# A change to a kernel

A Trainium2 kernel in raw Bass. Each change is traced through the code before it is run; then its result is given, and at the end why.

## The inputs

From the reference program:

~~~python
D_MODEL = 1024
BATCH = 1
SEQ = 128
DEPTH = 2
DEC_BATCH = 1
DEC_SEQ = 256
PAST_LEN = 128
GRID_W = 64
HEAD_DIM = 64
N_Q_HEADS = 8
N_KV_HEADS = 2
GROUP = N_Q_HEADS // N_KV_HEADS
ATT_W = N_Q_HEADS * HEAD_DIM
KV_W = N_KV_HEADS * HEAD_DIM
N_FREQ = HEAD_DIM // 4
ROPE_THETA = 10000.0
CONV_W = 512
POOL_W = 512
POOL_SIZES = (2, 4, 8, 16)
POOL_GROUPS = 4
POOL_GC = POOL_W // POOL_GROUPS
N_BRANCH = 4
BRANCH_W = 512
D_FF = -(-(8 * D_MODEL) // (3 * 256)) * 256
BLOCK = 128
WINDOW = 128
EPS = 1e-6
NEG = -1e30
kernel_name = "hybrid_diffusion_prefix_trunk_step"
_drawn_inputs = setup_inputs
def setup_inputs(seed: int = 0) -> dict:
    key = jax.random.key(seed)
    ks = jax.random.split(key, 32)
    n = lambda k, s, sc: jax.random.normal(k, s, jnp.float32) * sc
    n_in = 2 * ATT_W + 4 * KV_W + 3 * CONV_W + POOL_W + N_BRANCH * D_MODEL
    cshape = (DEC_BATCH, DEPTH, PAST_LEN, N_KV_HEADS, HEAD_DIM)
    return {
        'x_prompt': n(ks[0], (BATCH, SEQ, D_MODEL), 1.0),
        'x_sample': n(ks[1], (DEC_BATCH, DEC_SEQ, D_MODEL), 1.0),
        'cache_k_attn': n(ks[2], cshape, 1.0),
        'cache_v_attn': n(ks[3], cshape, 1.0),
        'cache_k_win': n(ks[4], cshape, 1.0),
        'cache_v_win': n(ks[5], cshape, 1.0),
        'c': n(ks[6], (DEC_BATCH, D_MODEL), 1.0),
        'c_ctx': n(ks[7], (D_MODEL,), 1.0),
        'w_mod': n(ks[8], (DEPTH, D_MODEL, 6 * D_MODEL), 0.5 * D_MODEL ** -0.5),
        'b_mod': n(ks[9], (DEPTH, 6 * D_MODEL), 0.01),
        'g_mix': 1.0 + n(ks[10], (DEPTH, D_MODEL), 0.02),
        'g_ffn': 1.0 + n(ks[11], (DEPTH, D_MODEL), 0.02),
        'w_in': n(ks[12], (DEPTH, D_MODEL, n_in), D_MODEL ** -0.5),
        'gq_attn': 1.0 + n(ks[13], (DEPTH, HEAD_DIM), 0.02),
        'gk_attn': 1.0 + n(ks[14], (DEPTH, HEAD_DIM), 0.02),
        'gq_win': 1.0 + n(ks[15], (DEPTH, HEAD_DIM), 0.02),
        'gk_win': 1.0 + n(ks[16], (DEPTH, HEAD_DIM), 0.02),
        'sink_win': n(ks[17], (DEPTH, N_Q_HEADS), 0.5),
        'conv_w': n(ks[18], (DEPTH, 3, CONV_W), 3 ** -0.5),
        'pool_w': n(ks[19], (DEPTH, POOL_GROUPS, POOL_GC, POOL_GC), POOL_GC ** -0.5),
        'pool_scale': 1.0 + n(ks[20], (DEPTH, POOL_W), 0.1),
        'w_branch': n(ks[21], (DEPTH, N_BRANCH, BRANCH_W, D_MODEL), BRANCH_W ** -0.5),
        'w_out': n(ks[22], (DEPTH, D_MODEL, D_MODEL), D_MODEL ** -0.5),
        'w_gate_up': n(ks[23], (DEPTH, D_MODEL, 2 * D_FF), D_MODEL ** -0.5),
        'w_down': n(ks[24], (DEPTH, D_FF, D_MODEL), D_FF ** -0.5),
    }
def setup_inputs(seed=0):
    import zlib
    import numpy as np
    out = dict(_drawn_inputs(seed))
    spreads = {}
    factors = {'cache_k_attn': 6.536,
     'cache_v_attn': 5.238,
     'cache_k_win': 5.266,
     'cache_v_win': 4.307,
     'b_mod': 3.164,
     'g_mix': 2.835,
     'g_ffn': 7.342,
     'gq_attn': 8.0,
     'gk_attn': 2.848,
     'gq_win': 8.0,
     'gk_win': 2.725,
     'sink_win': 8.0,
     'pool_scale': 2.87}
    for name, (base, spread) in spreads.items():
        noise = np.random.default_rng([zlib.crc32(name.encode()), seed]).standard_normal(out[name].shape)
        drawn = base * np.exp(spread * noise) if base else spread * noise
        out[name] = __import__('jax').numpy.asarray(drawn.astype(out[name].dtype))
    for name, factor in factors.items():
        out[name] = (out[name] * factor).astype(out[name].dtype)
    return out
~~~

## The kernel

This version passes the check below. Parts that the changes do not touch are left out, as marked.

~~~python
from contextlib import ExitStack
import numpy as np
import concourse.bass as bass
import concourse.mybir as mybir
P = 128
F32 = mybir.dt.float32
F32R = mybir.dt.float32r
ALU = mybir.AluOpType
ACT = mybir.ActivationFunctionType
AXX = mybir.AxisListType.X
DEPTH = 2
D = 1024
DC = D // P
T_LAT, T_CTX = 256, 128
T = T_LAT + T_CTX
TT = T // P
PAST = 128
HD = 64
# ... lines 19 to 23 left out
CW = 512
CC = CW // P
# ... lines 26 to 28 left out
EPS = 1e-6
NEG = -1e30
SCALE = HD ** -0.5
# ... lines 32 to 37 left out
RING = 4
# ... lines 39 to 76 left out
def plan():
    units, slab_of = [], []
    def add(kind, indices, K, slab):
# ... lines 80 to 89 left out
        for kind, c0 in (("u", C_U), ("gb", C_GB), ("gc", C_GC), ("pv", C_PV)):
# ... lines 91 to 102 left out
    for s in range(4):
        k0 = 0
        for q, K in enumerate((6, 6, 5, 5)):
            add("down", (2 * s, 2 * s + 1), K, ("down", s, k0, K))
            for u in units[-2:]:
                u.update(k0=k0, first=q == 0, last=q == 3)
            k0 += K
    base = {}
    for n, u in enumerate(units):
        base.setdefault(u["kind"], n)
    U = len(units)
# ... lines 114 to 134 stand in the diff
        if k % 2 == 0:
            j = k // 2
            now += [("probsT", j - 1)] if 0 < j <= 24 else []
            now += [("scores", j)] if j < 24 else []
        else:
            j = (k - 1) // 2
            now += [("attn", j - 1)] if j >= 1 else []
            now += [("scale", j)] if j < 24 else []
        steps.append(now)
    n_attn = range(P0, base["gate"] + 32)
    weight = sum(units[n]["K"] for n in n_attn)
# ... lines 146 to 153 left out
    for x, at in enumerate((3, 5, 8, 10, 12, 14)):
# ... lines 155 to 166 left out
UNITS, SLABS, HOOKS, BASE, LAST_UNIT = plan()
U, S = len(UNITS), len(SLABS)
# ... lines 169 to 173 left out
    def __init__(self, sem, per_layer, before=0, step=1):
        self.sem, self.per_layer, self.before, self.step = sem, per_layer, before, step
    def __call__(self, l, k):
        return self.sem, (l * self.per_layer + (k + self.before + 1)) * self.step
class Steps:
    def __init__(self, sem, sizes, name):
        self.sem, self.sizes, self.name = sem, sizes, name
        self.offset, self.n, self.marks = 0, 0, []
    def made(self, instruction):
        instruction.then_inc(self.sem, 1)
        self.n += 1
        return self.sem, self.offset + self.n
# ... lines 186 to 193 left out
def program(nc, io, sizes):
    with ExitStack() as ctx:
        base = (nc.sbuf_base + 63) // 64 * 64
        top = base
        def place(name, shape, dt=F32, at=None):
            nonlocal top
            size = 4 * int(np.prod(shape[1:]))
            size = (size + 31) // 32 * 32
            if at is None:
                at, top = top, top + size
            place.end = at + size
            return nc.alloc_sbuf_tensor_at(name, shape, dt, offset=at)
# ... lines 206 to 211 left out
        G = top
        f_hi = place("f_hi", [P, FC, T], F32R)
        f_lo = place("f_lo", [P, FC, T], F32R)
        br_hi = place("br_hi", [P, 16, T], F32R, at=G)
        br_lo = place("br_lo", [P, 16, T], F32R, at=G + 16 * T * 4)
        Z = G + 2 * 16 * T * 4
        merged = place("merged", [P, DC, T], at=Z)
        gate_t = place("gate_t", [P, 4, T], at=Z + DC * T * 4)
        assert place.end <= top
        Q1, Q2 = G + 8 * T * 4, G + 24 * T * 4
        q_sq = place("q_sq", [P, 2, T], at=Q1)
        q_raw = place("q_raw", [P, 3, T], at=place.end)
        q_rot = place("q_rot", [P, T_LAT], at=place.end)
        pw = place("pw", [P, CC, P], at=place.end)
        assert place.end <= Q1 + 8 * T * 4
        v_t = place("v_t", [P, 2, T], at=Q2)
        q_mix = place("q_mix", [P, 2, T], at=place.end)
        k_past = place("k_past", [P, 2, KVW], at=place.end)
        k_out = place("k_out", [P, 2, KVW], at=place.end)
# ... lines 231 to 243 stand in the diff
        tok = place("tok", [P, TT, D], at=G)
        vec_raw = place("vec_raw", [NV, DEPTH, P], at=G + TT * D * 4)
        c_raw = place("c_raw", [2 * DC, P], at=place.end)
        start_w = place("start_w", [P, 4, SLAB], at=place.end)
        assert place.end <= Z
# ... lines 249 to 251 left out
        x_acc = place("x_acc", [P, T], at=place.end)
        keys = place("keys", [P, 2, PAST + T])
        vals = place("vals", [P, 2, 1 + TT, KVW])
        A0 = top
        prob = place("prob", [P, 2, 2, PAST + T_LAT])
# ... lines 257 to 261 left out
        ff_f = place("ff_f", [P, 2, T], at=place.end)
        assert place.end <= top
# ... lines 264 to 270 left out
        mod_row = place("mod_row", [P, 2, 2 * P])
        sink = place("sink", [P, DEPTH, NQ])
# ... lines 273 to 281 stand in the diff
        def psum(name, shape):
            return ctx.enter_context(nc.psum_tensor(name, shape, F32))
        bank = psum("bank", [P, RING, 512])
        sc = psum("sc", [P, 2, 512])
        tr = psum("tr", [P, 2, 512])
        def signal(name, per_layer, before=0, step=1):
            return Signal(ctx.enter_context(nc.semaphore(name)), per_layer, before, step)
        slab_in = [signal(f"slab_in{s}", S // RING, step=32) for s in range(RING)]
        start_in = [signal(f"start_in{s}", 0, step=32) for s in range(6)]
        mod_in = [signal(f"mod_in{s}", (10, 6)[s], step=32) for s in range(2)]
        next_in = signal("next_in", 8, step=32)
        unit_done = signal("unit_done", U, before=RING)
# ... lines 294 to 300 stand in the diff
        scores = signal("scores", 24)
        probs_turned = signal("probs_turned", 24)
# ... lines 303 to 307 left out
        pooled = signal("pooled", 4)
# ... lines 309 to 332 left out
        lo_ready = signal("lo_ready", U, before=8)
        vec_ready = signal("vec_ready", 1)
        x_ms_ready = signal("x_ms_ready", 2)
        x_normed = signal("x_normed", 16)
# ... lines 337 to 343 stand in the diff
        attn_ready = signal("attn_ready", 24)
        mod_ready = signal("mod_ready", 16)
        next_ready = signal("next_ready", 8, before=8)
        gain_ready = signal("gain_ready", 2)
        conv_ready = signal("conv_ready", 4)
        conv_split = signal("conv_split", 4)
        pool_ready = signal("pool_ready", 4)
        pool_split = signal("pool_split", 4)
# ... lines 352 to 358 left out
        dve_step = ctx.enter_context(nc.semaphore("dve_step"))
        x_rs_ready = signal("x_rs_ready", 2)
        q_rs_ready = signal("q_rs_ready", 10)
        x_summed = signal("x_summed", 16, before=8)
        pads_zeroed = signal("pads_zeroed", 2)
        pool_step = ctx.enter_context(nc.semaphore("pool_step"))
# ... lines 365 to 373 left out
        def load_vector(engine, k):
            rows = [
                (V_BMOD, 48, io["b_mod"]), (V_GMIX, 8, io["g_mix"]), (V_GFFN, 8, io["g_ffn"]),
                (V_CONV, 12, io["conv_w"]), (V_PSC, 4, io["pool_scale"]),
            ]
            if k < 5:
                r, n, src = rows[k]
                src = src.rearrange("l a (k p) -> (a k) l p", p=P) if k == 3 else src.rearrange("l (k p) -> k l p", p=P)
                engine.dma_start(vec_raw[r:r + n, :, :], src).then_inc(vectors_in.sem, 16)
            elif k < 9:
                g = k - 5
                src = io[("gq_attn", "gk_attn", "gq_win", "gk_win")[g]].unsqueeze(1).unsqueeze(0)
                engine.dma_start(vec_raw[V_GAIN + g:V_GAIN + g + 1, :, :].rearrange("a l (r c) -> a l r c", r=2),
                                 src.broadcast_to([1, DEPTH, 2, HD])).then_inc(vectors_in.sem, 16)
            else:
                src = io["sink_win"].rearrange("l h -> (l h)").unsqueeze(0)
                engine.dma_start(sink[:, :, :].rearrange("p l h -> p (l h)"), src.broadcast_to([P, DEPTH * NQ]))\
                    .then_inc(vectors_in.sem, 16)
# ... lines 392 to 397 left out
        def run_hooks(engine, l, n, it, hook, takes):
            hooks = HOOKS[n]
# ... lines 400 to 407 left out
        def load_mod(engine, w, l, columns, done):
            src = io["w_mod"][l].rearrange("(k p) c -> p k c", p=P)
            to = w.rearrange("p (k c) -> p k c", k=DC)
            for k in (slice(4, 8), slice(0, 4)):
                engine.dma_start(to[:, k, :], src[:, k, columns]).then_inc(done, 16)
# ... lines 413 to 421 left out
        def _(sp):
            def slab(l, s, it=0, per=0):
                slot = s % RING
                before, wrap = (s - RING) % S, U if s < RING else 0
                sp.wait_ge(*lo_ready(l, LAST_UNIT[before] - wrap + it * (2 * per)))
                dst, done = raw[:, slot, :], slab_in[slot].sem
                def load(to, rows):
                    sp.dma_start(to, rows).then_inc(done, 16)
                def columns(w, c0, n=256, K=DC, r0=0):
                    to = dst[:, 0:K * n].rearrange("p (k c) -> p k c", k=K)
# ... lines 432 to 435 left out
                if what[0] == "in":
                    c0 = bass.ds(what[1] + it * (2 * D), 256) if per else what[1]
                    w = io["w_in"][l].rearrange("(k p) c -> p k c", p=P)
                    to = dst.rearrange("p (k c) -> p k c", k=DC)
# ... lines 440 to 442 left out
                elif what[0] == "pair":
                    w = io["w_in"][l].rearrange("(k p) c -> p k c", p=P)
                    to = dst.rearrange("p (k g c) -> p k g c", k=DC, g=2)
                    for g in (1, 0):
                        load(to[:, :, g, :], w[:, :, what[1] + 256 * g:what[1] + 256 * g + P])
                elif what[0] in ("branch", "heads"):
                    _, branch, c0 = what
                    to = dst[:, 0:4 * 256].rearrange("p (k c) -> p k c", k=4)
# ... lines 451 to 461 left out
                elif what[0] == "gu":
                    w = io["w_gate_up"][l].rearrange("(k p) c -> p k c", p=P)
                    to = dst.rearrange("p (k c) -> p k c", k=DC)
# ... lines 465 to 482 left out
            with sp.Fori(0, DEPTH) as l:
                for s in range(0, a0):
                    if s == stores:
                        for m, name in enumerate(("attn", "win")):
# ... lines 487 to 489 left out
                            sp.dma_start(io["v_" + name][0, l].rearrange("t h c -> t (h c)"), vals[:, m, TT, :]).then_inc(kv_stored.sem, 16)
# ... lines 491 to 501 left out
            for t in range(TT):
                sp.wait_ge(*evicted(0, 2 * DEPTH + 2 * t + 1))
                to = io["y_sample"][0, P * t:P * t + P, :] if t < 2 else io["y_prompt"][0]
                sp.dma_start(to, tok[:, t, :]).then_inc(y_stored.sem, 16)
            sp.wait_ge(*kv_stored(DEPTH - 1, 0))
            sp.wait_ge(*y_stored(0, TT - 1))
        @block.tensor
        def _(pe):
            def parts(n, k):
                K = UNITS[n]["K"]
# ... lines 512 to 535 left out
            def unit(l, n, it=0, per=0):
                u = UNITS[n]
                pe.wait_ge(*lo_ready(l, n + it * per))
                first, last = u.get("first", True), u.get("last", True)
# ... lines 540 to 543 left out
            def three_units(l, n, chunk_ready):
                for m in range(n, n + 3):
                    pe.wait_ge(*lo_ready(l, m))
# ... lines 547 to 575 left out
            reader = {}
            def claim(b):
                if reader.get(b):
                    pe.wait_ge(*reader[b])
            def hook(l, what, i, it):
                if what == "mod":
# ... lines 582 to 587 left out
                    mod_matmul(sc[:, slot, :], mod_w[:, slot, :], mod_sum.sem)
                elif what == "sel":
                    pe.wait_ge(*mod_row_ready(l, mod_index(i, it)))
                    mod_select(sc[:, i % 2, :], mod_row[:, i % 2, :], mod_col.sem)
# ... lines 592 to 598 left out
                elif what == "stat":
                    pe.wait_ge(*q_copied(l, i))
                    claim(1)
                    pe.matmul(tr[:, 1, 0:T_LAT], const[:, K_PERM:K_PERM + P], q_raw[:, i % 3, LAT], start=True, stop=True)
                    for t in range(TT):
                        ins = pe.matmul(tr[:, 1, T_LAT + 2 * t:T_LAT + 2 * t + 2], q_sq[:, i % 2, P * t:P * t + P],
                                        const[:, K_HEAD:K_HEAD + 2], start=True, stop=True)
                    ins.then_inc(q_stat.sem, 1)
                    reader[1] = q_mixed(l, i)
                elif what == "rnorm":
                    pe.wait_ge(*q_rs_ready(l, i))
                    claim(0)
                    for t in range(TT):
# ... lines 612 to 620 stand in the diff
                    for t in range(TT):
                        ins = pe.transpose(tr[:, 0, P * t:P * t + P], v_t[:, i, P * t:P * t + P], ident)
# ... lines 623 to 629 stand in the diff
                elif what == "cache":
                    pe.wait_ge(*past_in(l, 0))
                    claim(1)
                    pe.transpose(tr[:, 1, 0:P], k_past[:, i, :], ident).then_inc(past_turned.sem, 1)
# ... lines 634 to 640 stand in the diff
                    ks = slice(0, PAST + T_LAT) if t < 2 else slice(PAST + T_LAT, PAST + T)
                    for g in range(2):
                        a = slice(64 * g, 64 * g + 64)
                        ins = pe.matmul(sc[:, g, 0:ks.stop - ks.start], q[a, 4 * m + c, P * t:P * t + P], keys[a, m, ks],
# ... lines 645 to 655 left out
                elif what == "attn":
# ... lines 657 to 661 left out
                    reader[0] = attn_ready(l, i)
                    tiles = (0, 1, 2) if t < 2 else (3,)
                    for b, v in enumerate(tiles):
                        for g in range(2):
                            ins = pe.matmul(tr[64 * g:64 * g + 64, 0, 384:512], vals[:, m, v, 64 * g:64 * g + 64],
                                            prob_t[:, i % 2, g, b, :], start=b == 0, stop=v == tiles[-1])
                    ins.then_inc(attn_out.sem, 1)
# ... lines 669 to 675 stand in the diff
                    ins.then_inc(pooled.sem, 1)
            def after(l, n, it=0):
                run_hooks(pe, l, n, it, hook, ("mod_next", "sel_next"))
            pe.nop().then_inc(unit_done.sem, RING)
            pe.wait_ge(*loaded(0, 2))
            pe.transpose(tr[:, 1, 0:2 * DC], c_raw[:, :], const[0:2 * DC, K_ID:K_ID + 2 * DC]).then_inc(turned.sem, 1)
            pe.wait_ge(*tok_in(0, TT - 1))
            for k in range(DC):
                if k >= RING:
                    pe.wait_ge(*x_ready(0, k - RING - 8))
                for t in range(TT):
# ... lines 687 to 689 left out
            for l in range(DEPTH):
                if l:
                    pe.wait_ge(*evicted(0, 2 * l - 1))
                pe.transpose(tr[:, 0, P * l:P * l + NV], vec_raw[:, l, :], const[0:NV, K_ID:K_ID + NV]).then_inc(turned.sem, 1)
# ... lines 694 to 708 left out
            with pe.Fori(0, DEPTH) as l:
                reader.clear()
# ... lines 711 to 716 left out
                for n in range(3, N_AC):
                    if n == N_G + 4:
# ... lines 719 to 726 stand in the diff
                    for n in range(N_AC, N_AC + 16):
                        if n == N_AC + 4:
# ... lines 729 to 744 left out
                for n in range(N_D, U):
                    if n < N_D + 8 and n % 2 == 0:
                        pe.wait_ge(*ff_split(l, UNITS[n]["k0"] + UNITS[n]["K"] - 1))
                    unit(l, n)
            pe.wait_ge(*x_ready(DEPTH - 1, 15))
            for k in range(2 * TT):
                if k >= RING:
                    pe.wait_ge(*evicted(0, 2 * DEPTH + (k - RING)))
# ... lines 753 to 757 left out
        def _(act):
            def split(l, n, it=0, per=0, spi=0):
                u = UNITS[n]
                s = u["slab"]
                act.wait_ge(*slab_in[s % RING](l, s // RING + it * (spi // RING)))
                act.wait_ge(*unit_done(l, n - RING + it * per))
                to, src = weights_of(n, w_hi)
                act.copy(to, src).then_inc(hi_ready.sem, 1)
            def post(l, n, it=0, per=0):
# ... lines 767 to 782 left out
                act.wait_ge(*unit_done(l, n + it * per))
                if kind == "norm":
# ... lines 785 to 787 left out
                    if i >= 3:
                        act.wait_ge(*q_mixed(l, i - 3))
# ... lines 790 to 792 left out
                elif kind == "u":
                    act.copy(cu[:, i % 2, :], ps).then_inc(conv_in.sem, 1)
                elif kind == "gb":
                    act.copy(cgb[:, i % 2, :], ps).then_inc(conv_in.sem, 1)
                elif kind == "pv":
                    if i == 0:
                        act.wait_ge(*pads_zeroed(l, 1))
                    if i >= 2:
                        act.wait_ge(*pooled(l, i - 2))
                    act.copy(pin[:, i % 2, 16:16 + T_LAT], ps[:, LAT])
# ... lines 803 to 809 stand in the diff
            def square(l, k):
                act.wait_ge(*x_ready(l, k))
                act.wait_ge(*x_summed(l, k - 2))
                act.activation(x_sq[:, k % 2, :], x[:, k % 8, :], ACT.Square).then_inc(x_squared.sem, 1)
            def hook(l, what, i, it):
# ... lines 815 to 822 left out
                elif what == "mod":
# ... lines 824 to 827 left out
                    act.copy(mod_row[:, i % 2, :], sc[:, i % 2, 0:2 * P]).then_inc(mod_row_ready.sem, 1)
# ... lines 829 to 839 left out
                elif what == "kout":
                    act.wait_ge(*k_turned(l, i))
                    act.copy(k_out[:, i, :], tr[:, 1, 0:P]).then_inc(k_out_ready.sem, 1)
                elif what == "cache":
                    act.wait_ge(*past_turned(l, i))
                    act.copy(keys[:, i, 0:PAST], tr[:, 1, 0:P]).then_inc(past_ready.sem, 1)
                elif what == "scores":
                    act.wait_ge(*max_ready(l, i))
# ... lines 848 to 855 stand in the diff
                        act.activation(s_se, s_sd, ACT.Exp).then_inc(sink_exp.sem, 1)
                elif what == "probsT":
# ... lines 858 to 861 left out
                    act.copy(prob_t[:, i % 2, :, 0:nb, :], tr[:, :, 0:P * nb].rearrange("p g (b q) -> p g b q", b=nb))\
                        .then_inc(probs_t_ready.sem, 1)
                elif what == "attn":
                    m, c, t = i // 12, i % 12 // 3, i % 3
                    act.wait_ge(*attn_out(l, i))
                    act.copy(br_hi[:, 8 + 4 * m + c, P * t:P * t + P], tr[:, 0, 384:512]).then_inc(attn_hi.sem, 1)
                elif what == "conv":
                    act.wait_ge(*conv_ready(l, i))
                    act.copy(br_hi[:, i, LAT], cy[:, i % 2, 0:T_LAT])
                    act.copy(br_hi[:, i, CTX], cy[:, i % 2, T_LAT + 1:T + 1]).then_inc(conv_hi.sem, 1)
# ... lines 872 to 878 stand in the diff
                def round_chunk(d):
                    act.wait_ge(*h_full(l, 8 * which + d))
                    act.copy(h_hi[:, d, :], nf[:, d % 4, :]).then_inc(h_hi_ready.sem, 1)
                act.wait_ge(*gain_ready(l, which))
                for d in range(DC):
# ... lines 884 to 886 left out
                    for c, part in enumerate((LAT, CTX)):
                        ins = act.activation(nf[:, d % 4, part], nx[:, d % 4, part], ACT.Identity,
                                             scale=gain[:, which, d, c:c + 1], bias=modc[:, shift + d, c:c + 1])
# ... lines 890 to 893 left out
            def slot(l, n, it=0, per=0, spi=0, ahead=True):
                run_hooks(act, l, n, it, hook, ("load_next", "mod_next"))
                if ahead:
                    split(l, n + LOOKAHEAD, it, per, spi)
                post(l, n, it, per)
# ... lines 899 to 904 stand in the diff
            for k in range(DC):
                act.wait_ge(*x_ready(0, k - 8))
# ... lines 907 to 914 left out
            with act.Fori(0, DEPTH) as l:
# ... lines 916 to 923 left out
                for d in range(DC):
                    act.wait_ge(*merge_done(l, 24 + d))
                    act.mul(br_hi[:, d, :], merged[:, d, :], 0.5).then_inc(merged_hi.sem, 1)
# ... lines 927 to 937 left out
        def _(dve):
            chain = Steps(dve_step, sizes, "dve")
            def split(l, n, it=0, per=0):
                dve.wait_ge(*hi_ready(l, n + it * per))
                to, src = weights_of(n, w_lo)
                hi, _ = weights_of(n, w_hi)
                dve.tensor_tensor(to, src, hi.bitcast(F32), ALU.subtract).then_inc(lo_ready.sem, 1)
            def lo_part(to, x_, hi, scale=None):
                if scale is None:
                    return dve.tensor_tensor(to, x_, hi.bitcast(F32), ALU.subtract)
                return dve.scalar_tensor_tensor(to, x_, scale, hi.bitcast(F32), ALU.mult, ALU.subtract)
# ... lines 949 to 956 left out
            def before_split(l, n, it, per):
                u = UNITS[n]
                kind, i = u["kind"], u["i"]
                ps = bank[:, n % RING, 0:T]
                if kind == "out":
                    dve.wait_ge(*unit_done(l, n))
                    residual(l, n, i)
                elif kind == "down" and u["last"]:
                    dve.wait_ge(*unit_done(l, n))
                    residual(l, n, 8 + i)
                elif kind == "b":
                    dve.wait_ge(*unit_done(l, n + it * per))
                    dve.wait_ge(*ff_made[i % 2])
                    dve.tensor_tensor(ff_f[:, i % 2, :], ff_s[:, i % 2, :], ps, ALU.mult).then_inc(ff_prod.sem, 1)
                elif kind == "gc":
                    dve.wait_ge(*unit_done(l, n))
                    dve.wait_ge(*conv_in(l, 4 * (i // 2) + 3))
                    if i == 0:
                        dve.wait_ge(*pads_zeroed(l, 1))
                    dve.tensor_tensor(cz[:, 1:1 + T_LAT], cu[:, i % 2, LAT], ps[:, LAT], ALU.mult)
                    made["z"] = chain.made(dve.tensor_tensor(cz[:, 2 + T_LAT:2 + T], cu[:, i % 2, CTX], ps[:, CTX], ALU.mult))
                elif kind == "proj":
                    b, d = i // 8, i % 8
                    dve.wait_ge(*unit_done(l, n + it * per))
                    dve.wait_ge(*gate_ready(l, i + it * 8))
                    t = gate_t[:, d % 4, :]
                    if b == 0:
                        dve.scalar_tensor_tensor(merged[:, d, :], t, 1.0, ps, ALU.add, ALU.mult).then_inc(merge_done.sem, 1)
                    else:
                        made["t"] = chain.made(dve.scalar_tensor_tensor(t, t, 1.0, ps, ALU.add, ALU.mult))
            def after_split(l, n, it, per):
# ... lines 988 to 1000 left out
                elif kind == "gc":
                    y, n1 = cy[:, i % 2, :], ZL - 2
                    tap = [vec[:, V_CONV + 4 * r + i:V_CONV + 4 * r + i + 1] for r in range(3)]
                    dve.wait_ge(*made["z"])
# ... lines 1005 to 1014 left out
                    dve.tensor_tensor(y[:, T_LAT + 1:T + 1], y[:, T_LAT + 1:T + 1], cgb[:, i % 2, CTX], ALU.mult)\
                        .then_inc(conv_ready.sem, 1)
# ... lines 1017 to 1038 left out
                elif kind == "proj" and i >= 8:
                    d = i % 8
                    dve.wait_ge(*made["t"])
                    m = merged[:, d, :]
                    dve.tensor_tensor(m, m, gate_t[:, d % 4, :], ALU.add).then_inc(merge_done.sem, 1)
            def mod_columns(c, src, b, done):
                dve.tensor_tensor(modc[:, c, :], src.rearrange("p (y c) -> p y c", c=2),
                                  b.unsqueeze(2).broadcast_to([P, 2, 2]), ALU.add).then_inc(done, 1)
            def hook(l, what, i, it):
                if what == "sel":
                    dve.wait_ge(*mod_col(l, mod_index(i, it)))
                    c = 16 + 2 * i + it * 12 if i < 12 else 40 + it * 2
                    mod_columns(bass.ds(c, 2), sc[:, i % 2, 0:4], vec[:, bass.ds(c, 2)], mod_ready.sem)
# ... lines 1052 to 1056 left out
                elif what == "stat":
                    g = i if i < 2 else (i - 2) // 4
                    gi = V_GAIN + (2 * g + 1 if i < 2 else 2 * g)
                    own, other = vec[:, gi:gi + 1], vec[:, gi + 4:gi + 5]
# ... lines 1061 to 1068 stand in the diff
                                                             const[:, K_COS:K_COS + T_LAT], ALU.mult, ALU.mult))
                    s2 = chain.made(dve.tensor_scalar(mix[:, CTX], q_raw[:, i % 3, CTX], own, None, ALU.mult))
# ... lines 1071 to 1080 stand in the diff
                        .then_inc(v_ready.sem, 1)
                elif what == "scores":
                    m, t = i // 12, i % 3
                    nk = PAST + T_LAT if t < 2 else T_CTX
                    dve.wait_ge(*scores(l, i))
                    if m == 1 and t < 2:
                        at = PAST + P * (1 - t)
                        blk = sc[:, :, at:at + P]
                        mask = const[:, K_MASK + P * t:K_MASK + P * t + P].unsqueeze(1).broadcast_to([P, 2, P])
                        s = chain.made(dve.tensor_tensor(blk, blk, mask, ALU.add))
# ... lines 1091 to 1103 stand in the diff
                    nk = PAST + T_LAT if i % 3 < 2 else T_CTX
                    dve.wait_ge(*exps(l, i))
                    total = s_sum[i % 2]
                    if i >= 12:
                        dve.wait_ge(*sink_exp(l, i - 12))
                        s = chain.made(dve.tensor_tensor(total, total, s_se, ALU.add))
                        dve.wait_ge(*s)
                    s = chain.made(dve.reciprocal(s_r, total))
                    dve.wait_ge(*s)
                    for g in range(2):
                        v = prob[:, i % 2, g, 0:nk]
                        ins = dve.tensor_scalar(v, v, s_r[:, g:g + 1], None, ALU.mult)
                    ins.then_inc(probs_ready.sem, 1)
                elif what == "attn":
# ... lines 1118 to 1122 left out
                    lo_part(br_lo[:, 8 + 4 * m + c, part], tr[:, 0, 384:512], br_hi[:, 8 + 4 * m + c, part])\
                        .then_inc(attn_ready.sem, 1)
                elif what == "conv":
                    dve.wait_ge(*conv_hi(l, i))
                    lo_part(br_lo[:, i, LAT], cy[:, i % 2, 0:T_LAT], br_hi[:, i, LAT])
                    lo_part(br_lo[:, i, CTX], cy[:, i % 2, T_LAT + 1:T + 1], br_hi[:, i, CTX]).then_inc(conv_split.sem, 1)
# ... lines 1129 to 1135 stand in the diff
                dve.tensor_scalar(x_ms, tr[:, 0, 0:TT], EPS, None, ALU.add).then_inc(x_ms_ready.sem, 1)
            def norm(l, which):
                sc_, g_ = (M_SC1, M_SC2)[which], (V_GMIX, V_GFFN)[which]
                dve.wait_ge(*(next_ready(l, -1) if which == 0 else mod_ready(l, 11)))
                dve.scalar_tensor_tensor(gain[:, which, :, :], modc[:, sc_:sc_ + 8, :], 1.0,
                                         vec[:, g_:g_ + 8].unsqueeze(2).broadcast_to([P, DC, 2]), ALU.add, ALU.mult)\
                    .then_inc(gain_ready.sem, 1)
                def low(d):
                    dve.wait_ge(*h_hi_ready(l, 8 * which + d))
                    lo_part(h_lo[:, d, :], nf[:, d % 4, :], h_hi[:, d, :]).then_inc(h_ready.sem, 1)
                dve.wait_ge(*x_bcast(l, which))
                for d in range(DC):
                    if d >= 4:
                        dve.wait_ge(*h_full(l, 8 * which + d - 4))
                    dve.tensor_tensor(nx[:, d % 4, :], x[:, d, :], tr[:, 0, 0:T], ALU.mult).then_inc(x_normed.sem, 1)
                    if d >= 2:
                        low(d - 2)
                low(DC - 2)
# ... lines 1154 to 1162 stand in the diff
            s = chain.made(dve.memset(cond[:, :, :], 0.0))
            dve.wait_ge(*cond_tanh(0, 1))
            s = chain.made(dve.scalar_tensor_tensor(cond_t[:, 0, :], cond_t[:, 0, :], 1.0, cond_t[:, 1, :], ALU.add, ALU.mult))
            dve.wait_ge(*s)
            for c in range(2):
                dve.tensor_scalar(cond[:, :, c], cond_t[:, 0, DC * c:DC * c + DC], 0.5, None, ALU.mult)\
                    .then_inc(cond_ready.sem, 1)
            for k in range(DC):
                dve.wait_ge(*turned(0, 1 + k))
                dve.tensor_copy(x[:, k, :], bank[:, k % RING, 0:T]).then_inc(x_ready.sem, 1)
            for l in range(DEPTH):
                dve.wait_ge(*turned(0, 1 + DC + 2 * l))
                dve.tensor_copy(vec_all[:, l, 0:NV], tr[:, 0, P * l:P * l + NV]).then_inc(evicted.sem, 1)
                dve.wait_ge(*turned(0, 2 + DC + 2 * l))
                dve.tensor_copy(vec_all[:, l, NV:NVX], tr[:, 0, 256 + 4 * l:256 + 4 * l + 4]).then_inc(evicted.sem, 1)
# ... lines 1178 to 1182 left out
            with dve.Fori(0, DEPTH) as l:
# ... lines 1184 to 1200 left out
                for d in range(DC):
                    dve.wait_ge(*merged_hi(l, d))
                    lo_part(br_lo[:, d, :], merged[:, d, :], br_hi[:, d, :], 0.5).then_inc(merged_split.sem, 1)
# ... lines 1204 to 1222 left out
        def _(pool):
            chain = Steps(pool_step, sizes, "pool")
            def add_square(l, k):
# ... lines 1226 to 1228 left out
                if k % 8 == 1:
                    pool.tensor_tensor(x_acc[:, :], x_sq[:, 0, :], x_sq[:, 1, :], ALU.add).then_inc(x_summed.sem, 2)
                    return
                pool.wait_ge(*x_summed(l, k - 1))
                pool.tensor_tensor(x_acc[:, :], x_acc[:, :], x_sq[:, k % 2, :], ALU.add).then_inc(x_summed.sem, 1)
# ... lines 1234 to 1241 stand in the diff
            with pool.Fori(0, DEPTH) as l:
                rms(l, 0)
# ... lines 1244 to 1247 left out
                    pool.dma_start(vals[:, m, 0, :], io["cache_v_" + name][0, l].rearrange("t h c -> t (h c)"))\
                        .then_inc(vals_in.sem, 16)
# ... lines 1250 to 1258 stand in the diff
                        pool.memset(pin[:, :, :], 0.0).then_inc(pads_zeroed.sem, 1)
                for k in range(8):
# ... lines 1261 to 1264 left out
SHAPES_OUT = {
    "y_prompt": (1, T_CTX, D), "y_sample": (1, T_LAT, D),
# ... lines 1267 to 1269 left out
def build(make, shapes, sizes):
    nc = make()
    io = {n: nc.dram_tensor(f"in_{n}", s, F32, kind="ExternalInput").ap() for n, s in shapes.items()}
    io |= {n: nc.dram_tensor(f"out_{n}", s, F32, kind="ExternalOutput").ap() for n, s in SHAPES_OUT.items()}
# ... lines 1274 to 1288 left out
~~~

## The check

Each version is built for the chip and then run in the instruction-level simulator with its race detector on. The run must end, and the outputs must be finite and agree with the reference within bounds. A version can fail by a data race, a semaphore race, a deadlock, NaN or inf, wrong values, a read of memory that it has not written, or a refusal by the build. The simulator fills memory that was never written with NaN and refuses most reads of bytes that still belong to an earlier tile.

## Change 1, to the kernel above

~~~diff
--- before.py
+++ after.py
@@ -114,21 +114,22 @@
     hooks = [[] for _ in range(U)]
     for n, u in enumerate(units[:12]):
         if u["kind"] == "norm":
-            hooks[n + 2].append(("rnorm", u["i"]))
+            if u["i"] < 2:
+                hooks[n + 2].append(("rnorm", u["i"]))
             hooks[n + 1].append(("stat", u["i"]))
         else:
             hooks[n + 1].append(("vt", u["i"]))
-    hooks[4].append(("kout", 0))
-    hooks[6].append(("kout", 1))
-    hooks[7].append(("cache", 0))
-    hooks[9].append(("cache", 1))
+    hooks[4].insert(0, ("kout", 0))
+    hooks[6].insert(0, ("kout", 1))
+    hooks[7].insert(0, ("cache", 0))
+    hooks[9].insert(0, ("cache", 1))
     P0, G0 = base["u"], base["gate"]
     for n in range(P0, G0):
         if units[n]["kind"] == "gc":
             hooks[n + 1].append(("conv", units[n]["i"]))
         if units[n]["kind"] == "pv":
-            hooks[n + 1].append(("pool", units[n]["i"]))
-            hooks[n + 2].append(("poolsplit", units[n]["i"]))
+            hooks[n + 3].append(("pool", units[n]["i"]))
+            hooks[n + 4].append(("poolsplit", units[n]["i"]))
     steps = []
     for k in range(50):
         now = []
@@ -231,13 +232,13 @@
         assert place.end <= Q2 + 8 * T * 4
         ZL = 1 + T_LAT + 1 + T_CTX + 1
         PL = 16 + T_LAT + 16 + T_CTX + 16
-        cu = place("cu", [P, 2, T], at=Z)
-        cgb = place("cgb", [P, 2, T], at=place.end)
+        pin = place("pin", [P, 2, PL], at=Z)
+        ps_a = place("ps_a", [P, PL], at=place.end)
+        ps_b = place("ps_b", [P, PL], at=place.end)
         cz = place("cz", [P, ZL], at=place.end)
         cy = place("cy", [P, 2, ZL - 1], at=place.end)
-        pin = place("pin", [P, 2, PL], at=place.end)
-        ps_a = place("ps_a", [P, PL], at=place.end)
-        ps_b = place("ps_b", [P, PL], at=place.end)
+        cu = place("cu", [P, 2, T], at=place.end)
+        cgb = place("cgb", [P, 2, T], at=place.end)
         assert place.end <= top, (place.end, top)
         nx = place("nx", [P, 4, T], at=Z)
         nf = place("nf", [P, 4, T], at=place.end)
@@ -273,9 +274,10 @@
         nsink = place("nsink", [P, NQ])
         st = place("st", [P, 64])
         exponent = place("exponent", [P, 1])
+        q_rs = place("q_rs", [P, 10, 2 * TT])
         assert top <= nc.sbuf_usable_end, (top, nc.sbuf_usable_end)
         x_ms, x_rs = st[:, 0:3], st[:, 4:7]
-        q_ms, q_rs = [st[:, 8 + 8 * i:14 + 8 * i] for i in range(2)], [st[:, 24 + 8 * i:30 + 8 * i] for i in range(2)]
+        q_ms = [st[:, 8 + 8 * i:14 + 8 * i] for i in range(2)]
         s_max, s_nm, s_sum = st[:, 40:42], [st[:, 42 + 2 * i:44 + 2 * i] for i in range(2)], [st[:, 46 + 2 * i:48 + 2 * i] for i in range(2)]
         s_sd, s_se, s_r = st[:, 50:52], st[:, 52:54], st[:, 54:56]
         ident = const[:, K_ID:K_ID + P]
@@ -294,7 +296,7 @@
         x_stat = signal("x_stat", 2)
         x_bcast = signal("x_bcast", 2)
         q_stat = signal("q_stat", 10)
-        q_bcast = signal("q_bcast", 10)
+        q_bcast = signal("q_bcast", 2)
         v_turned = signal("v_turned", 2)
         k_turned = signal("k_turned", 2)
         past_turned = signal("past_turned", 2)
@@ -337,7 +339,7 @@
         h_ready = signal("h_ready", 16)
         q_ms_ready = signal("q_ms_ready", 10)
         q_mixed = signal("q_mixed", 10)
-        qk_ready = signal("qk_ready", 10)
+        k_ready = signal("k_ready", 2)
         v_ready = signal("v_ready", 2)
         max_ready = signal("max_ready", 24)
         probs_ready = signal("probs_ready", 24)
@@ -612,9 +614,9 @@
                         for g in range(2):
                             c = 2 * t + g
                             ins = pe.matmul(tr[64 * g:64 * g + 64, 0, P * t:P * t + P],
-                                            q_rs[i % 2][:, c:c + 1].broadcast_to([P, 64]), ident, start=True, stop=True)
+                                            q_rs[:, i, c:c + 1].broadcast_to([P, 64]), ident, start=True, stop=True)
                     ins.then_inc(q_bcast.sem, 1)
-                    reader[0] = qk_ready(l, i)
+                    reader[0] = k_ready(l, i)
                 elif what == "vt":
                     pe.wait_ge(*v_copied(l, i))
                     claim(0)
@@ -623,7 +625,7 @@
                     ins.then_inc(v_turned.sem, 1)
                     reader[0] = v_ready(l, i)
                 elif what == "kout":
-                    pe.wait_ge(*qk_ready(l, i))
+                    pe.wait_ge(*k_ready(l, i))
                     claim(1)
                     pe.transpose(tr[:, 1, 0:P], keys[:, i, PAST + T_LAT:PAST + T], ident).then_inc(k_turned.sem, 1)
                     reader[1] = k_out_ready(l, i)
@@ -634,7 +636,8 @@
                     reader[1] = past_ready(l, i)
                 elif what == "scores":
                     m, c, t = i // 12, i % 12 // 3, i % 3
-                    pe.wait_ge(*qk_ready(l, 2 + 4 * m + c))
+                    pe.wait_ge(*q_mixed(l, 2 + 4 * m + c))
+                    pe.wait_ge(*k_ready(l, m))
                     pe.wait_ge(*past_ready(l, m))
                     if i:
                         pe.wait_ge(*exps(l, i - 1))
@@ -669,7 +672,8 @@
                 elif what == "pool":
                     pe.wait_ge(*pool_ready(l, i))
                     pe.wait_ge(*pw_in(l, 0))
-                    n = BASE["pv"] + 8 * (i // 2) + i % 2
+                    n = BASE["pv"] + 8 * (i // 2) + i % 2 + 1
+                    pe.wait_ge(*lo_ready(l, n + 4))
                     for to, at in ((LAT, 16), (CTX, 32 + T_LAT)):
                         ins = pe.matmul(bank[:, n % RING, to], pw[:, i, :], pin[:, i % 2, at:at + to.stop - to.start],
                                         start=True, stop=True)
@@ -719,8 +723,8 @@
                         pe.wait_ge(*conv_split(l, CC - 1))
                     if n == N_G + 16 + 4:
                         pe.wait_ge(*pool_split(l, CC - 1))
-                    if UNITS[n - 4]["kind"] == "pv" and n >= 4:
-                        pe.wait_ge(*pool_split(l, UNITS[n - 4]["i"]))
+                    if n >= 5 and UNITS[n - 5]["kind"] == "pv":
+                        pe.wait_ge(*pool_split(l, UNITS[n - 5]["i"]))
                     unit(l, n)
                     after(l, n)
                 with pe.Fori(0, 2) as it:
@@ -803,7 +807,7 @@
                     act.copy(pin[:, i % 2, 32 + T_LAT:32 + T], ps[:, CTX]).then_inc(pool_in.sem, 1)
                 elif kind == "gate":
                     if n == N_G:
-                        act.wait_ge(*pooled(l, CC - 1))
+                        act.wait_ge(*conv_ready(l, CC - 1))
                     act.activation(gate_t[:, i % 4, :], ps, ACT.Tanh, scale=0.5).then_inc(gate_ready.sem, 1)
                 elif kind == "a":
                     act.activation(ff_t[:, i % 2, :], ps, ACT.Tanh, scale=0.5).then_inc(ff_tanh.sem, 1)
@@ -848,8 +852,10 @@
                     if i >= 2:
                         act.wait_ge(*probs_turned(l, i - 2))
                     nk = PAST + T_LAT if i % 3 < 2 else T_CTX
+                    c = 2 + 4 * (i // 12) + i % 12 // 3
                     for g in range(2):
-                        ins = act.activation(prob[:, i % 2, g, 0:nk], sc[:, g, 0:nk], ACT.Exp, scale=SCALE,
+                        r = 2 * (i % 3) + g
+                        ins = act.activation(prob[:, i % 2, g, 0:nk], sc[:, g, 0:nk], ACT.Exp, scale=q_rs[:, c, r:r + 1],
                                              bias=s_nm[i % 2][:, g:g + 1], accum_out=s_sum[i % 2][:, g:g + 1])
                     ins.then_inc(exps.sem, 1)
                     if i >= 12:
@@ -872,7 +878,7 @@
                 elif what == "poolsplit":
                     act.wait_ge(*pooled(l, i))
                     n = BASE["pv"] + 8 * (i // 2) + i % 2
-                    act.activation(br_hi[:, 4 + i, :], bank[:, n % RING, 0:T], ACT.Identity,
+                    act.activation(br_hi[:, 4 + i, :], bank[:, (n + 1) % RING, 0:T], ACT.Identity,
                                    scale=vec[:, V_PSC + i:V_PSC + i + 1]).then_inc(pool_hi.sem, 1)
             def norm(l, which):
                 shift = (M_SH1, M_SH2)[which]
@@ -899,6 +905,8 @@
             for t in range(TT):
                 rows = io["x_sample"][0, P * t:P * t + P, :] if t < 2 else io["x_prompt"][0]
                 act.dma_start(tok[:, t, :], rows).then_inc(tok_in.sem, 16)
+            for k in range(10):
+                load_vector(act, k)
             act.wait_ge(*turned(0, 0))
             act.activation(cond_t[:, 0, :], tr[:, 1, 0:2 * DC], ACT.Tanh, scale=0.5).then_inc(cond_tanh.sem, 1)
             act.copy(cond_t[:, 1, :], tr[:, 1, 0:2 * DC]).then_inc(cond_tanh.sem, 1)
@@ -1061,8 +1069,12 @@
                     dve.wait_ge(*q_stat(l, i))
                     if i >= 2:
                         dve.wait_ge(*q_rs_ready(l, i - 2))
-                    dve.tensor_scalar(q_ms[i % 2], tr[:, 1, T_LAT:T_LAT + 6], EPS, None, ALU.add).then_inc(q_ms_ready.sem, 1)
-                    mix = q_mix[:, i % 2, :]
+                    ms = tr[:, 1, T_LAT:T_LAT + 6]
+                    if i < 2:
+                        dve.tensor_scalar(q_ms[i % 2], ms, EPS, None, ALU.add).then_inc(q_ms_ready.sem, 1)
+                    else:
+                        dve.tensor_scalar(q_ms[i % 2], ms, EPS, SCALE ** -2, ALU.add, ALU.mult).then_inc(q_ms_ready.sem, 1)
+                    mix = q_mix[:, i % 2, :] if i < 2 else q[:, i - 2, :]
                     s = chain.made(dve.scalar_tensor_tensor(q_rot[:, :], tr[:, 1, 0:T_LAT], other, const[:, K_SIN:K_SIN + T_LAT],
                                                             ALU.mult, ALU.mult))
                     s2 = chain.made(dve.scalar_tensor_tensor(mix[:, LAT], q_raw[:, i % 3, LAT], own,
@@ -1071,10 +1083,10 @@
                     dve.wait_ge(*s2)
                     dve.tensor_tensor(mix[:, LAT], mix[:, LAT], q_rot[:, :], ALU.add).then_inc(q_mixed.sem, 1)
                 elif what == "rnorm":
-                    to = keys[:, i, PAST:PAST + T] if i < 2 else q[:, i - 2, :]
+                    to = keys[:, i, PAST:PAST + T]
                     dve.wait_ge(*q_bcast(l, i))
                     dve.wait_ge(*q_mixed(l, i))
-                    dve.tensor_tensor(to, q_mix[:, i % 2, :], tr[:, 0, 0:T], ALU.mult).then_inc(qk_ready.sem, 1)
+                    dve.tensor_tensor(to, q_mix[:, i % 2, :], tr[:, 0, 0:T], ALU.mult).then_inc(k_ready.sem, 1)
                 elif what == "vt":
                     dve.wait_ge(*v_turned(l, i))
                     dve.tensor_copy(vals[:, i, 1:1 + TT, :], tr[:, 0, 0:T].rearrange("p (t c) -> p t c", c=P))\
@@ -1091,13 +1103,15 @@
                         dve.wait_ge(*s)
                     s = chain.made(dve.reduce_max(s_max, sc[:, :, 0:nk], AXX))
                     dve.wait_ge(*s)
-                    nm = s_nm[i % 2]
+                    nm, c = s_nm[i % 2], i % 12 // 3
+                    rs = q_rs[:, 2 + 4 * m + c, 2 * t:2 * t + 2]
+                    top_ = dve.scalar_tensor_tensor(nm, s_max, -1.0, rs, ALU.mult, ALU.mult)
                     if m == 0:
-                        dve.tensor_scalar(nm, s_max, -SCALE, None, ALU.mult).then_inc(max_ready.sem, 1)
+                        top_.then_inc(max_ready.sem, 1)
                     else:
-                        c = i % 12 // 3
                         two = nsink[:, c:c + 5:4]
-                        s = chain.made(dve.scalar_tensor_tensor(nm, s_max, -SCALE, two, ALU.mult, ALU.min))
+                        dve.wait_ge(*chain.made(top_))
+                        s = chain.made(dve.tensor_tensor(nm, nm, two, ALU.min))
                         dve.wait_ge(*s)
                         dve.tensor_tensor(s_sd, nm, two, ALU.subtract).then_inc(max_ready.sem, 1)
                 elif what == "scale":
@@ -1129,7 +1143,7 @@
                 elif what == "poolsplit":
                     n = BASE["pv"] + 8 * (i // 2) + i % 2
                     dve.wait_ge(*pool_hi(l, i))
-                    lo_part(br_lo[:, 4 + i, :], bank[:, n % RING, 0:T], br_hi[:, 4 + i, :],
+                    lo_part(br_lo[:, 4 + i, :], bank[:, (n + 1) % RING, 0:T], br_hi[:, 4 + i, :],
                             vec[:, V_PSC + i:V_PSC + i + 1]).then_inc(pool_split.sem, 1)
             def mean_square(l, which):
                 dve.wait_ge(*x_stat(l, which))
@@ -1154,9 +1168,13 @@
                 low(DC - 1)
             def slot(l, n, it=0, per=0, ahead=True):
                 run_hooks(dve, l, n, it, hook, ("sel_next",))
-                before_split(l, n, it, per)
+                first = UNITS[n]["kind"] in ("out", "down")
+                if first:
+                    before_split(l, n, it, per)
                 if ahead:
                     split(l, n + LOOKAHEAD, it, per)
+                if not first:
+                    before_split(l, n, it, per)
                 after_split(l, n, it, per)
             made, ff_made = {}, {}
             dve.nop().then_inc(lo_ready.sem, 8)
@@ -1234,8 +1252,6 @@
             def rms(l, which):
                 pool.wait_ge(*x_ms_ready(l, which))
                 pool.tensor_tensor(x_rs, x_ms, exponent[:, 0:1].broadcast_to([P, TT]), ALU.pow).then_inc(x_rs_ready.sem, 1)
-            for k in range(10):
-                load_vector(pool, k)
             pool.wait_ge(*chain.made(pool.memset(exponent[:, :], -0.5)))
             for k in range(DC):
                 add_square(0, k - 8)
@@ -1250,9 +1266,7 @@
                 pool.dma_start(pw[:, :, :], io["pool_w"][l].rearrange("g c e -> c g e")).then_inc(pw_in.sem, 16)
                 for i in range(10):
                     pool.wait_ge(*q_ms_ready(l, i))
-                    if i >= 2:
-                        pool.wait_ge(*q_bcast(l, i - 2))
-                    pool.tensor_tensor(q_rs[i % 2], q_ms[i % 2], exponent[:, 0:1].broadcast_to([P, 2 * TT]), ALU.pow)\
+                    pool.tensor_tensor(q_rs[:, i, :], q_ms[i % 2], exponent[:, 0:1].broadcast_to([P, 2 * TT]), ALU.pow)\
                         .then_inc(q_rs_ready.sem, 1)
                     if i == 0:
                         pool.memset(cz[:, :], 0.0).then_inc(pads_zeroed.sem, 1)
~~~

### Trace

1. The diff, hunk by hunk.
- plan(): rnorm only for i<2; kout and cache go to the front of their hook lists; pool and poolsplit move to pv+3 and pv+4.
- Z region: pin, ps_a, ps_b first, then cz, cy, cu, cgb.
- q_rs becomes its own [P,10,6] tile; q_ms keeps two slots.
- q_bcast counts 2 per layer; qk_ready (10) becomes k_ready (2).
- PE: rnorm reads q_rs[:, i, c]; kout waits k_ready; scores waits q_mixed and k_ready; pool writes bank pv+1 after a lo_ready wait; pool_split is awaited at pv+5.
- ACT: gate waits conv_ready; Exp scale is q_rs[:, c, r]; poolsplit reads bank pv+1; load_vector is issued here.
- DVE: stat folds SCALE**-2 into q_ms and writes q directly; max uses q_rs; split precedes before_split except for out and down.
- Pool: the q_bcast wait and the load_vector calls go.

2. Algebra of the query scaling. For i>=2 q_ms = (ms+EPS)*64, and the power -0.5 gives rms**-1 * 0.125, which holds SCALE. scores puts queries on the output partitions (lhsT is a q slice of tile t), so a [P,1] scale is per query. Column 2t+g matches rnorm's c = 2*t+g; ACT uses r = 2*(i%3)+g, DVE 2t:2t+2. The mask is added before a positive scale. In m==1, min(-s_max*rs, two) equals the old form. The values hold, and an activation takes a [P,1] pointer scale by the Trainium skill's ScalarE page.

3. Z layout in bytes. pin 0-3456, ps_a -5184, ps_b -6912, cz -8480, cy -11584, cu -14656, cgb -17728. gate_t is 12288-18432 and merged 0-12288. Does gate 0 overwrite live cu or cgb? ACT waits conv_ready(l, 3), whose increment sits on the last cgb read, and the DVE queue is strict FIFO. Closed.
Does merged[:,0] (0-1536) or merged[:,1] (-3072) overwrite pin? With pv at P0+6, 7, 14, 15 and gate at P0+16, pool 3 runs at N_G+2 and DVE's poolsplit 3 at N_G+3, behind pool_hi and pooled. The first proj is at N_G+4 or later, by the conv_split wait there. Closed.
Does Pool's pin memset hit nx? It follows q_ms_ready(l,0), which DVE makes after low(7), which waits h_hi_ready, after ACT's nx reads. Closed.

4. Pool's bank. For pv n=b the matmul goes to bank (b+1)%4 after unit b+3, behind lo_ready(b+5). LOOKAHEAD is not printed. ACT's slot runs split(n+LOOKAHEAD) before post(n), and unit's printed wait is lo_ready alone, which fits a LOOKAHEAD of 3. Then lo_ready(b+5) comes from slot b+2, after post(b+1), the reader of that bank. Unit b+5 reuses it and first waits pool_split(i). i=1 uses bank b+2, waits lo_ready(b+6), and is released before unit b+6. The lo_ready wait at b+3 needs DVE slot b+2, behind nothing later on PE. Closed as far as printed.

5. DVE's split before before_split. With 3 ahead, lo_ready(n) comes from slot n-3, and before_split(n-4) precedes that. The bank of n-4 has been read before unit n writes it. split(n+3) needs ACT's slot n split, which needs unit n-1. No cycle is printed. out and down keep the old order.

6. kout at the front. k0's rnorm hook precedes hook 4, and k_ready(l,0) comes from DVE in that earlier slot. claim(1) takes the previous stat's q_mixed. ACT's copy answers in the same hook. Same for cache, with past_in. Closed.

7. k_ready and q. q_mixed follows both halves of q: the CTX write s2 is awaited before the final add. PE waits q_mixed(l, 2+4m+c), so q is ordered. tr bank 0 is released by k_ready for i<2 only, as rnorm exists only there. q's address is left out.

8. q_rs: which wait covers each read? Writer: Pool, `pool.tensor_tensor(q_rs[:, i, :], ...)`, then `q_rs_ready`, value 10l+i+1. Readers of entries 2 to 9: DVE's `rs = q_rs[:, 2 + 4 * m + c, 2 * t:2 * t + 2]` and ACT's scale.
PE's `pe.wait_ge(*q_rs_ready(l, i))` stands in rnorm, which now runs for i=0,1 only. The other printed wait is DVE's stat: `if i >= 2: dve.wait_ge(*q_rs_ready(l, i - 2))`. In layer 0 stat 2 awaits 1, stat 4 awaits 3 (entry 2), and stat 9, the last, awaits 8 (entries 0 to 7).
Score 0 (m=0, c=0) reads entry 2: covered by stat 4. Score 17 (m=1, c=1) reads entry 7: covered by stat 9. Score 18 (m=1, c=2, t=0) reads entry 8: value 9 is needed, and the largest awaited is 8. Scores 21 to 23 read entry 9, needing 10.

9. Is entry 8 ordered some other way? DVE waits scores(l,18); PE made that after q_mixed(l,8), k_ready(l,1), past_ready and exps(l,17). q_mixed comes from DVE, not Pool; k_ready reaches back to q_rs 1 at most. ACT waits max_ready, from DVE. Pool's other signals: pads_zeroed comes in the i==0 trip, before entries 8 and 9. What follows on Pool is `for k in range(8):` (body left out), and its squares of the second norm feed x_summed, which needs x_ready from the out units, after attention. The old kernel ordered this by rnorm on PE and q_bcast on DVE for all ten; both are gone for i>=2. So Pool's writes of entries 8 and 9 and DVE's reads in scores 18 to 23 have no semaphore between them. Queues of different engines are unsynchronised by the Trainium skill's overview page. Timing would usually place Pool well ahead, so the value may be right, yet nothing orders it.

10. Remaining places. q_ms WAR: stat i waits q_rs_ready(i-2), which suffices. Layer 1's Pool write of q_rs[:, i] follows q_ms_ready(1,i) from DVE, after all layer 0 scores and, through exps, ACT's reads. q_rs adds 240 bytes, padded to 256. load_vector on ACT increments the same vectors_in; its destinations lie below Z and in sink, and the waits use the full count. Operands are F32 in SBUF or single PSUM reads, legal for their engines.

11. Forecast: a data race on q_rs entries 8 and 9, Pool's write against DVE's scale of the maximum (and ACT's Exp behind it), first at score 18 of layer 0. The missing order holds on every schedule, while the other places close. The remaining doubt is a wait in left-out lines.

Verdict before the run: it fails with a data race (chance of passing: 13 in 100).

### Result

The version failed with a data race.

~~~text
RaceCondition: Single-core race (core 0)
READ(q_rs_106) without proper synchronization with prior op WRITE(q_rs_106) which is Pool instruction #30, but this READ is only synchronized with Pool instructions through #29.
Prior Instruction I-10016 :  PL TensorTensor wait:S[q_ms_ready]>=R[Pool_tmp_10013] out=[dt.float32@q_rs_106_set+48:[[60, 128], [1, 6]]] in=[dt.float32@st_104_set+8:[[64, 128], [1, 6]], dt.float32@exponent_105_set:[[1, 128], [0, 6]]] op=AluOpType.pow  update:S[q_rs_ready]++1
Current Instruction I-8650 : DVE TensorScalarPtr wait:S[dve_step]>=R[DVE_tmp_8647] out=[dt.float32@st_104_set+42:[[64, 128], [1, 2]]] in=[dt.float32@st_104_set+40:[[64, 128], [1, 2]], -1, dt.float32@q_rs_106_set+48:[[60, 128], [1, 2]]] op0=AluOpType.mult reverse0=False op1=AluOpType.mult reverse1=False apply_transpose=False is_tensor_scalar_addr=False is_scalar_tensor_tensor=True is_tensor_tensor_scan=False negate_second_output=False  update:S[dve_step]++1
~~~

## Trying a fix

Steps 8 and 9 found this fault. The message's q_rs offset 48 is entry 8, six floats each: Pool instruction #30 writes it, and DVE's read at score 18 is ordered only through #29. The maximum's scale needs its own q_rs_ready wait; max_ready then orders ACT's Exp.

~~~diff
--- before.py
+++ after.py
@@ -1105,4 +1105,5 @@
                     dve.wait_ge(*s)
                     nm, c = s_nm[i % 2], i % 12 // 3
+                    dve.wait_ge(*q_rs_ready(l, 2 + 4 * m + c))
                     rs = q_rs[:, 2 + 4 * m + c, 2 * t:2 * t + 2]
                     top_ = dve.scalar_tensor_tensor(nm, s_max, -1.0, rs, ALU.mult, ALU.mult)
~~~

Every read of a query's entry now follows its Pool write, on DVE directly and on ACT through max_ready. Pool needs only q_ms_ready from earlier stat hooks, so no cycle appears. Awaiting entries 8 and 9 also orders Pool's q_ms reads before layer 1's first two stat writes. No tile or count changes. The remaining risk is a fault hidden behind the first, in the moved Z tiles, the pool bank or q's earlier writes, where lines are left out. Chance of passing: 85 in 100.

The patched version passed the check.

The run confirms that DVE's wait removes the race and that nothing else in the version fails the check; the patched version was not run on a chip. The patch cures the fault. For scores 0 to 17 the wait repeats an order that stat 9 had already given, and scores 18 and 21 gain it. It keeps the whole change and gives up only DVE's freedom to run ahead of Pool there. No other printed place needs mending.

## Why change 1 failed

The rule that decides the case is that engines are independent, and unsynchronised access to one memory is a real hazard, as the Trainium skill's overview page says. In the first kernel `rnorm` ran for all ten entries: PE waited `q_rs_ready` before its matmuls and DVE waited `q_bcast` after them, so Pool's result was ordered before its use.

On a chip. A chip could read a stale scale; Pool's usual lead makes that unlikely (not run).

The trace in hindsight. Steps 8 and 9 decided it, and they hold: stat 9 "awaits 8 (entries 0 to 7)", and score 18 needs value 9. The byte sums of step 3 recount, from 3456 to 17728, as do the 240 bytes of step 10.

Step 10's reason for `q_ms` is incomplete. The wait it names stands under `if i >= 2:`, so it does not cover stats 0 and 1 of layer 1, which write the slots that Pool read for entries 8 and 9 of layer 0. Likely the second norm ordered these, through `x_rs_ready` and `x_bcast`, though the printed lines do not show that norm's calls; the patched version's wait orders them directly.

Step 4 rested on a guessed LOOKAHEAD of 3, and step 5 took it over; step 7 left the address of `q` open. Step 11's doubt about waits in left-out lines is settled for entry 8. Entry 9 and ACT's Exp were not reported separately; the same wait orders both. The patched version settles the other places only for the simulator.

To carry over. When a change removes a stage that carried a producer's semaphore wait and moves the read of that producer's buffer to another engine, compute for each entry the largest value of the producer's semaphore that the new reader has awaited, directly or through another engine's signal, including the last entries, where a wait lagging by two falls short.
